# A change to a kernel

A Trainium2 kernel in raw Bass for eight cores. Each change is traced through the code before it is run; then its result is given, and at the end why.

## The inputs

From the reference program:

~~~python
D_MODEL = 1024
BATCH = 1
SEQ = 512
DEPTH = 1
N_META = 16
MLA_HEADS = 8
QK_NOPE_DIM = 128
QK_ROPE_DIM = 64
V_HEAD_DIM = 128
Q_LORA_RANK = 384
KV_LORA_RANK = 256
ROPE_THETA = 10000.0
Q_BLOCK = 128
SOFTMAX_SCALE = (QK_NOPE_DIM + QK_ROPE_DIM) ** -0.5
D_ATTN = MLA_HEADS * V_HEAD_DIM
SSM_HEADS = 16
SSM_HEAD_DIM = 64
SSM_GROUPS = 2
HEADS_PER_GROUP = SSM_HEADS // SSM_GROUPS
SSM_STATE = 128
SSM_CONV = 4
CHUNK = 128
D_SSM = SSM_HEADS * SSM_HEAD_DIM
D_XBC = D_SSM + 2 * SSM_GROUPS * SSM_STATE
D_MIX = D_ATTN + D_SSM
D_FF = 2816
FFN_CONV = 3
EPS = 1e-6
IN_SPLITS = (Q_LORA_RANK, KV_LORA_RANK, QK_ROPE_DIM, D_SSM, D_XBC, SSM_HEADS)
D_IN = sum(IN_SPLITS)
kernel_name = 'hymba_mla_ssd_convffn_layer'
_drawn_inputs = setup_inputs
def setup_inputs(seed: int = 0) -> dict:
    key = jax.random.key(seed)
    ks = jax.random.split(key, 26)
    f32 = jnp.float32
    def nrm(k, shape, scale):
        return scale * jax.random.normal(k, shape, f32)
    def gain(k, n):
        return 1.0 + 0.05 * jax.random.normal(k, (DEPTH, n), f32)
    dt0 = jnp.exp(jax.random.uniform(ks[17], (DEPTH, SSM_HEADS), f32, math.log(1e-3), math.log(1e-1)))
    return {
        'x': nrm(ks[0], (BATCH, SEQ, D_MODEL), 1.0),
        'meta_tokens': nrm(ks[1], (N_META, D_MODEL), 1.0),
        'norm_mix_pre': gain(ks[2], D_MODEL),
        'norm_mix_post': gain(ks[3], D_MODEL),
        'norm_ffn_pre': gain(ks[4], D_MODEL),
        'norm_ffn_post': gain(ks[5], D_MODEL),
        'w_in': nrm(ks[6], (DEPTH, D_MODEL, D_IN), D_MODEL ** -0.5),
        'q_a_norm': gain(ks[7], Q_LORA_RANK),
        'w_uq': nrm(ks[8], (DEPTH, Q_LORA_RANK, MLA_HEADS, QK_NOPE_DIM + QK_ROPE_DIM), Q_LORA_RANK ** -0.5),
        'kv_a_norm': gain(ks[9], KV_LORA_RANK),
        'w_ukv': nrm(ks[10], (DEPTH, KV_LORA_RANK, MLA_HEADS, QK_NOPE_DIM + V_HEAD_DIM), KV_LORA_RANK ** -0.5),
        'attn_out_norm': gain(ks[11], D_ATTN),
        'ssm_conv_w': nrm(ks[12], (DEPTH, SSM_CONV, D_XBC), SSM_CONV ** -0.5),
        'ssm_conv_b': nrm(ks[13], (DEPTH, D_XBC), 0.02),
        'ssm_dt_bias': dt0 + jnp.log(-jnp.expm1(-dt0)),
        'ssm_A_log': jnp.log(jax.random.uniform(ks[14], (DEPTH, SSM_HEADS), f32, 1.0, 16.0)),
        'ssm_D': 1.0 + 0.1 * jax.random.normal(ks[15], (DEPTH, SSM_HEADS), f32),
        'ssm_norm': gain(ks[16], D_SSM),
        'w_out': nrm(ks[18], (DEPTH, D_MIX, D_MODEL), D_MIX ** -0.5),
        'w_up': nrm(ks[19], (DEPTH, D_MODEL, 2 * D_FF), D_MODEL ** -0.5),
        'ffn_conv_w': nrm(ks[20], (DEPTH, FFN_CONV, 2 * D_FF), FFN_CONV ** -0.5),
        'ffn_conv_b': nrm(ks[21], (DEPTH, 2 * D_FF), 0.02),
        'w_down': nrm(ks[22], (DEPTH, D_FF, D_MODEL), D_FF ** -0.5),
    }
def setup_inputs(seed=0):
    import zlib
    import numpy as np
    out = dict(_drawn_inputs(seed))
    spreads = {}
    factors = {'ssm_conv_b': 3.247, 'ffn_conv_b': 3.312}
    for name, (base, spread) in spreads.items():
        noise = np.random.default_rng([zlib.crc32(name.encode()), seed]).standard_normal(out[name].shape)
        drawn = base * np.exp(spread * noise) if base else spread * noise
        out[name] = __import__('jax').numpy.asarray(drawn.astype(out[name].dtype))
    for name, factor in factors.items():
        out[name] = (out[name] * factor).astype(out[name].dtype)
    return out
~~~

## The kernel

This version passes the check below. Parts that the changes do not touch are left out, as marked.

~~~python
from contextlib import ExitStack
import concourse.bass as bass
import numpy as np
from concourse import mybir
F32 = mybir.dt.float32
F32R = mybir.dt.float32r
BF16 = mybir.dt.bfloat16
ALU = mybir.AluOpType
ACT = mybir.ActivationFunctionType
AX = mybir.AxisListType
P = 128
BANK = 512
CORES = 8
D, SEQ, META = 1024, 512, 16
TOK = META + SEQ
OWN = SEQ // CORES
HALO = 2
WIN = OWN + HALO
# ... lines 19 to 23 left out
KQ, KKV = R_Q // P, R_KV // P
SCALE = float(NOPE + ROPE) ** -0.5
SH, SP, GROUPS, STATE, TAPS = 16, 64, 2, 128, 4
# ... lines 27 to 29 left out
GC = HG * SP
# ... lines 31 to 33 left out
D_FF, FTAPS = 2816, 3
KF = D_FF // P
CF = 2 * KF
UPC = KF // 2
# ... lines 38 to 40 left out
CWIN = 70
# ... lines 42 to 57 left out
STREAM = (
    [("kd", KD * 80, True), ("kv0", D, True)]
    + [(f"q{i}", 2 * R_Q, True) for i in range(4)]
    + [("kv1", D, True)]
    + [("B0", D, True), ("B1", D, True)]
    + [("C0", D, True), ("C1", D, True)]
    + [(f"uq{i}", min(2, 9 - 2 * i) * BANK, False) for i in range(5)]
    + [(f"uk{i}", 4 * R_KV, False) for i in range(2)]
    + [(f"z{k}", D, True) for k in range(KD)]
    + [(f"uv{i}", 4 * KKV * DV, False) for i in range(2)]
# ... lines 68 to 74 stand in the diff
SPLIT_AT = {name: j for j, name in enumerate(SPLITS)}
SLOTS = 9
PARTS = 7
# ... lines 78 to 88 stand in the diff
        return i % SLOTS
    if i < FFN + EXTRA:
        return SLOTS + i - FFN
    turn = (i - FFN - EXTRA) % (SLOTS + EXTRA)
    return (FFN + turn) % SLOTS if turn < SLOTS else turn
def part_at(j):
    first = SPLIT_AT["up0"]
    if j < first:
        return j % PARTS
    turn = (j - first) % (PARTS + MORE)
    return PARTS + turn if turn < MORE else (first + turn - MORE) % PARTS
def before(place, i):
# ... lines 101 to 109 stand in the diff
def ffn_plan(c, i):
    return SPLIT_AT["up0"] + 4 * c + PARTS + min(c, 4) + i
def ahead(last, lead):
    last = min(last, len(SPLITS) - 1)
    return max(j for j in range(len(SPLITS)) if j <= last or AT[SPLITS[j]] <= AT[SPLITS[last]] + lead)
def upper_count(j):
    return sum(SPLITS[i] not in POOL_UPPER for i in range(j + 1))
def lower_count(j):
    return sum(on_pool(i) == on_pool(j) for i in range(j + 1))
def layer(nc, x_t, x_win, weights, vectors, skip, gains, cos, sin, rope_win, score_mask, y_t):
    with ExitStack() as ctx:
        def sem(name):
            return ctx.enter_context(nc.semaphore(name))
# ... lines 123 to 139 left out
        after = fixed("after", [P, P])
# ... lines 141 to 176 left out
        def at(name, shape, off, dt=F32):
            assert off * TB + size(shape, dt) <= POOL * TB, name
            return nc.alloc_sbuf_tensor_at(name, shape, dt, offset=pool0 + int(off * TB))
# ... lines 180 to 221 left out
        skip_d = at("skip_diagonal", [WIN, SH, WIN], 16)
        xs_tok = at("xs_tok", [WIN, D_SSM], 18)
        state = at("state", [P, D_SSM], 20)
        y_tm = at("y_tm", [WIN, D_SSM], 18)
        y_n = at("y_n", [WIN, D_SSM], 3)
# ... lines 227 to 240 stand in the diff
        h1 = late("h1", [WIN, D])
        h1_own = late("h1_own", [OWN, D])
        u_tm = [late(f"u_tm_{i}", [WIN, BANK]) for i in range(2)]
        cv = [late(f"ffn_conv_{i}", [P, 4, OWN]) for i in range(2)]
# ... lines 245 to 253 stand in the diff
        slots = [ring0 + i * 4 * D for i in range(SLOTS)] + [pool0 + (12 + 2 * e) * TB for e in range(EXTRA)]
        ring = [nc.alloc_sbuf_tensor_at(f"block_{i}", [P, D], F32, offset=o) for i, o in enumerate(slots)]
        kv_tok_hi = nc.alloc_sbuf_tensor_at("kv_tok_hi", [P, KEYT, R_KV], F32R, offset=o_more[0])
        probs_lo_end = nc.alloc_sbuf_tensor_at("probs_lo_end", [TOK - PAST * P, ROWS], F32R,
                                               offset=o_more[0] + 4 * KEYT * R_KV)
        assert 4 * (KEYT * R_KV + ROWS) <= 2 * 4 * D
        whi += [nc.alloc_sbuf_tensor_at(f"weights_hi_{PARTS + i}", [P, D], F32R, offset=o) for i, o in enumerate(o_more)]
        wlo = [nc.alloc_sbuf_tensor_at(f"weights_lo_{i}", [P, D], F32R, offset=o) for i, o in enumerate(slots)]
        ps = ctx.enter_context(nc.psum_tensor("ps", [P, 8, BANK], F32))
        s_x = [sem(f"x_landed_{k}") for k in range(KD)]
        s_vec, s_tab, s_xw, s_gain, s_h1_own, s_out = (
            sem(n) for n in ("vectors_landed", "tables_landed", "x_window_landed", "gains_landed", "h1_own_landed",
                             "out_written"))
        s_land = [sem(f"block_landed_{i}") for i in range(SLOTS + EXTRA)]
        s_used = sem("block_multiplied")
        s_hip = sem("upper_ready_pool")
        s_hi, s_lov, s_lop = sem("upper_ready"), sem("lower_ready_vector"), sem("lower_ready_pool")
        s_act, s_dve, s_pool = sem("scalar_steps"), sem("vector_steps"), sem("pool_steps")
        s_const = sem("constants_ready")
        s_ones = sem("ones_ready")
        s_xhi, s_xhia, s_xlo, s_sq, s_sqadd = (
            sem(n) for n in ("x_hi", "x_hi_scalar", "x_lo", "x_squared", "x_squares_added"))
        s_ss, s_rstd, s_rt, s_rtc = sem("x_square_sums"), sem("rstd"), sem("rstd_turned"), sem("rstd_t")
        s_evac = sem("tile_copied")
        s_dtx, s_dtl, s_dt, s_dtt, s_smt = (
            sem(n) for n in ("dt_biased", "dt_log", "dt_ready", "dt_turned", "dt_cols"))
        s_dtm, s_suf, s_wexp, s_wst = sem("dt_masked"), sem("decay_sums"), sem("decay_exps"), sem("state_weights")
        s_kswap, s_kpe = sem("k_pe_swapped"), sem("k_pe_ready")
        s_decm = sem("decays_times_cb")
        s_kvsum = sem("kv_squares_added")
        s_kvsq, s_kvss, s_rkv, s_kvt, s_kvturn, s_kvtok = (
            sem(n) for n in ("kv_squared", "kv_sums", "rstd_kv", "kv_t_ready", "kv_turned", "kv_tok_ready"))
        s_qn, s_qt, s_qnt = sem("q_normed"), sem("q_turned"), sem("q_t_ready")
        s_qrc, s_qpe, s_qturn, s_uqc = (
            sem(n) for n in ("q_rows_copied", "q_pe_rotated", "q_heads_turned", "q_heads_copied"))
        s_crow, s_cturn = sem("c_rows_copied"), sem("c_turned")
        s_qlc, s_qlhi, s_qllo = sem("q_lat_copied"), sem("q_lat_hi"), sem("q_lat_lo")
        s_kvhi, s_kvlo, s_kthi, s_ktlo = sem("kv_hi"), sem("kv_lo"), sem("kv_tok_hi"), sem("kv_tok_lo")
        s_plo = sem("probs_lo")
        s_S, s_max, s_exp, s_P, s_T, s_pt = (
            sem(n) for n in ("scores_ready", "max_ready", "exps_ready", "probs_ready", "probs_turned", "probs_t"))
        s_ztanh, s_zs = sem("z_tanh"), sem("z_silu")
        s_ol, s_olc = sem("o_lat_done"), sem("o_lat_copied")
        s_on, s_aturn, s_at, s_ahi, s_alo = (
            sem(n) for n in ("o_rows_normed", "o_turned", "attn_t", "attn_hi", "attn_lo"))
        s_conv, s_tanh, s_silu = sem("conv_done"), sem("conv_tanh"), sem("silu_ready")
        s_bturn, s_btok = sem("b_turned"), sem("b_tok_ready")
        s_xturn, s_xw_tok, s_xdte, s_st = (
            sem(n) for n in ("xs_turned", "xs_tok_copied", "xs_weighted", "state_done"))
        s_stc = sem("state_copied")
        s_amov, s_seg, s_dect, s_decx, s_dec2, s_skipd, s_cb, s_M = (
            sem(n) for n in ("acs_moving", "segments", "segments_subtracted", "decays", "decays_times_dt",
                             "skip_diagonal", "cb_ready", "mix_ready"))
# ... lines 307 to 322 stand in the diff
            slot, n = slot_of(name)
            return s_land[slot], 16 * (n + 1)
        def used(name):
            return s_used, AT[name] + 1
        def block_of(name):
            return ring[slot_of(name)[0]][:, 0:STREAM[AT[name]][1]]
# ... lines 329 to 339 left out
        TILES = [("kd", 80, WHOLE), ("kv0", P, WHOLE), ("kv1", P, WHOLE), ("B0", P, WHOLE), ("B1", P, WHOLE),
# ... lines 341 to 345 left out
        ST_SSQ, ST_RQ, ST_NM, ST_DEN, ST_RDEN, ST_Y, ST_TAIL, ST_LAST, ST_OSQ, ST_EPS = 0, 2, 4, 10, 16, 22, 30, 40, 50, 60
        eps = stat[:, ST_EPS:ST_EPS + 1]
        def col(c, n=P):
            return stat[0:n, c:c + 1]
        block = ctx.enter_context(nc.Block())
        @block.sync
        def _(sp):
            def load(i):
                name, n, _ = STREAM[i]
                slot = slot_at(i)
                if before(slot_at, i):
                    sp.wait_ge(s_used, before(slot_at, i)[-1] + 1)
                sp.dma_start(ring[slot][:, 0:n], weights[name]).then_inc(s_land[slot], 16)
            sp.dma_start(vec[:, :], vectors).then_inc(s_vec, 16)
            sp.dma_start(x32[:, 0, :], x_t[:, 0, :]).then_inc(s_x[0], 16)
            load(0)
            for k in range(1, KD):
                sp.dma_start(x32[:, k, :], x_t[:, k, :]).then_inc(s_x[k], 16)
            load(1)
            sp.dma_start(mask32[:, :], score_mask).then_inc(s_tab, 16)
            sp.dma_start(cos_t[:, :], cos).then_inc(s_tab, 16)
            sp.dma_start(sin_t[:, :], sin).then_inc(s_tab, 16)
            sp.dma_start(rope_q[:, :, :], rope_win).then_inc(s_tab, 16)
            sp.dma_start(skip_b[:, :], skip.broadcast_to([WIN, SH])).then_inc(s_tab, 16)
            for i in range(2, AT["xs0"]):
                load(i)
            sp.dma_start(xw[:, :], x_win).then_inc(s_xw, 16)
            for i in range(AT["xs0"], AT["out2"]):
                load(i)
            sp.wait_ge(s_alo, 1)
            for e in (0, 1, 5, 6):
                load(AT[f"up{e}"])
            for i in range(AT["out2"], AT["out4"]):
                load(i)
            sp.wait_ge(s_M, 1)
            load(AT["up2"])
# ... lines 382 to 388 stand in the diff
            load(AT["up4"])
            load(AT["up7"])
            sp.wait_ge(s_yn, GROUPS)
# ... lines 392 to 401 stand in the diff
            def step(ins):
                ins.then_inc(s_pool, 1)
                n[0] += 1
            def done():
                pool.wait_ge(s_pool, n[0])
            made = [0]
            def lower_upto(last, lead=LEAD):
                while made[0] <= ahead(last, lead):
                    j = made[0]
                    made[0] += 1
                    if on_pool(j):
                        w = STREAM[AT[SPLITS[j]]][1]
                        if SPLITS[j] in POOL_UPPER:
                            pool.wait_ge(*landed(SPLITS[j]))
                            pool.wait_ge(s_used, AT[SPLITS[before(part_at, j)[-1]]] + 1)
                            pool.tensor_copy(whi[part_at(j)][:, 0:w], block_of(SPLITS[j])).then_inc(s_hip, 1)
                            pool.wait_ge(s_hip, POOL_UPPER.index(SPLITS[j]) + 1)
                        else:
                            pool.wait_ge(s_hi, upper_count(j))
                        pool.tensor_tensor(lower_of(SPLITS[j]), block_of(SPLITS[j]),
                                           whi[part_at(j)][:, 0:w].bitcast(F32), ALU.subtract).then_inc(s_lop, 1)
            pool.memset(ones[:, :], 1.0).then_inc(s_ones, 1)
            pool.memset(col(ST_EPS), EPS).then_inc(s_ones, 1)
            for k in range(1, KD):
# ... lines 426 to 428 left out
                pool.tensor_tensor(sqsum[:, :], sqk[0][:, :] if k == 1 else sqsum[:, :], sqk[k][:, :],
                                   ALU.add).then_inc(s_sqadd, 1)
# ... lines 431 to 461 left out
            pool.tensor_tensor(kvsq[:, 0, :], kvsq[:, 0, :], kvsq[:, 1, :], ALU.add).then_inc(s_kvsum, 1)
# ... lines 463 to 470 left out
            pool.tensor_tensor(kv_lo[:, :, :], kv_t[:, :, :], kv_hi[:, :, :].bitcast(F32), ALU.subtract).then_inc(s_kvlo, 1)
# ... lines 472 to 474 left out
            lower_upto(SPLIT_AT["xs3"], 0)
            pool.wait_ge(s_ahi, 1)
            pool.tensor_tensor(attn_lo[:, :, :], attn_t[:, :, :], attn_hi[:, :, :].bitcast(F32), ALU.subtract)\
                .then_inc(s_alo, 1)
            pool.tensor_tensor(skip_d[:, :, :], over_h(ident[0:WIN, 0:WIN]), over_l(skip_b[:, :]), ALU.mult)\
                .then_inc(s_skipd, 1)
            lower_upto(SPLIT_AT["xs6"], 0)
# ... lines 482 to 492 stand in the diff
            sc = nc.scalar
            n = [0]
            def step(ins):
                ins.then_inc(s_act, 1)
                n[0] += 1
            def done():
                act.wait_ge(s_act, n[0])
            made = [0]
            def upper_upto(last, lead=LEAD):
                while made[0] <= ahead(last, lead):
                    j = made[0]
                    made[0] += 1
                    if SPLITS[j] in POOL_UPPER:
                        continue
                    w = STREAM[AT[SPLITS[j]]][1]
                    act.wait_ge(*landed(SPLITS[j]))
                    if before(part_at, j):
                        act.wait_ge(s_used, AT[SPLITS[before(part_at, j)[-1]]] + 1)
                    sc.activation(whi[part_at(j)][:, 0:w], block_of(SPLITS[j]), ACT.Copy).then_inc(s_hi, 1)
# ... lines 512 to 519 left out
            def rstd_of_parts(dst, last, bias, bias_ready, squared, signal):
                act.wait_ge(*bias_ready)
                act.wait_ge(*squared)
                step(sc.activation(dst, last, ACT.Ln, scale=1.0 / D, bias=bias))
                done()
                sc.activation(dst, dst, ACT.Exp, scale=-0.5).then_inc(signal, 1)
            sc.preload_act_table_set("natural_log_exp_and_others")
            act.wait_ge(s_vec, 16)
            for k in range(KD):
# ... lines 529 to 532 left out
                sc.activation(sqk[k][:, :], x32[:, k, :], ACT.Square).then_inc(s_sq, 1)
# ... lines 534 to 542 left out
            sc.activation(rstd_t[:, 1:2], ps[0:WIN, 6, 0:1], ACT.Copy, scale=0.5).then_inc(s_rtc, 1)
# ... lines 544 to 552 left out
            sc.activation(kvsq[:, 0, :], kvr[:, 0, :], ACT.Square).then_inc(s_kvsq, 1)
            upper_upto(SPLIT_AT["q3"])
            act.wait_ge(*used("q3"))
# ... lines 556 to 562 left out
            sc.activation(q_n[:, :], q_tm[:, :], ACT.Copy, scale=col(ST_RQ, WIN)).then_inc(s_qn, 1)
            act.wait_ge(s_evac, TILE["kv1"] + 1)
            sc.activation(kvsq[:, 1, :], kvr[:, 1, :], ACT.Square).then_inc(s_kvsq, 1)
# ... lines 566 to 570 left out
            sc.activation(smt[0:WIN, PAST, :], ps[0:WIN, 6, PAST * 48:KEYT * 48], ACT.Copy).then_inc(s_smt, 1)
# ... lines 572 to 654 left out
            act.wait_ge(*used("uv1"))
# ... lines 656 to 660 left out
            sc.activation(two(o_n[:, :]), o_rows, ACT.Copy, scale=col(ST_OSQ + 1, WIN)).then_inc(s_on, 1)
            upper_upto(SPLIT_AT["xs2"])
            sc.preload_act_table(ACT.Tanh)
            def xs_copies(m):
                act.wait_ge(s_xturn, m + 1)
                sc.activation(xs_tok[:, m * P:(m + 1) * P], ps[0:WIN, 5, 0:P], ACT.Copy).then_inc(s_xw_tok, 1)
            def state_copy(d):
                act.wait_ge(s_st, d + 1)
                sc.activation(state[:, 2 * d * P:2 * (d + 1) * P], ps[:, 6, 0:2 * P], ACT.Copy).then_inc(s_stc, 1)
            for m in range(XT + 2):
# ... lines 671 to 680 left out
                if m == 1:
                    act.wait_ge(s_at, 1)
                    sc.activation(attn_hi[:, :, :], attn_t[:, :, :], ACT.Copy).then_inc(s_ahi, 1)
# ... lines 684 to 688 left out
            for g in range(GROUPS):
                act.wait_ge(s_yg, g + 1)
                cols = slice(g * GC, (g + 1) * GC)
# ... lines 692 to 695 left out
                sc.activation(y_n[:, cols], y_tm[:, cols], ACT.Copy, scale=col(ST_Y + 2 + g, WIN)).then_inc(s_yn, 1)
                if g == 0:
                    upper_upto(SPLIT_AT["out7"])
            for g in range(GROUPS):
                act.wait_ge(s_ytc, g + 1)
                t = slice(4 * g, 4 * g + 4)
                sc.activation(ssm_hi[:, t, :], ssm_t[:, t, :], ACT.Copy).then_inc(s_shi, 1)
# ... lines 703 to 705 left out
            for half in range(2):
                act.wait_ge(*(used(f"out{2 * KD - 1}") if half else (s_mix, 1)))
                sc.activation(junk[:, half * BANK:(half + 1) * BANK], ps[0:WIN, 2 + half, :], ACT.Square,
                              accum_out=col(ST_TAIL + half, WIN)).then_inc(s_mixsq, 1)
# ... lines 710 to 712 left out
            for q in range(4):
                act.wait_ge(s_x2, q + 1)
                t = slice(2 * q, 2 * q + 2)
                sc.activation(x2hi[:, t, :], x2t[:, t, :], ACT.Copy).then_inc(s_x2hi, 1)
# ... lines 717 to 725 left out
            def u_copy(c):
                act.wait_ge(*used(f"up{4 * c + 3}"))
                act.wait_ge(s_rff, 1)
                if c >= 2:
                    act.wait_ge(s_ut, c - 1)
                sc.activation(u_tm[c % 2][:, :], ps[0:WIN, 4 + c % 2, :], ACT.Copy,
                              scale=col(ST_TAIL + 5, WIN)).then_inc(s_uc, 1)
            def value_tap(b):
                act.wait_ge(s_ut, b + 1)
                if b >= 2:
                    act.wait_ge(s_actf, b - 1)
                w, bias = V_FW + 2 * CF + KF + 2 * b, V_FB + KF + 2 * b
                sc.activation(cv[b % 2][:, 2, :], ps[:, 2 + b % 2, 2:2 + OWN], ACT.Identity, scale=vec[:, w:w + 1],
                              bias=vec[:, bias:bias + 1]).then_inc(s_vtap, 1)
            for c in range(UPC + 2):
                if c < UPC - 1:
# ... lines 742 to 786 stand in the diff
            ve = nc.vector
            n = [0]
            def step(ins):
                ins.then_inc(s_dve, 1)
                n[0] += 1
            def done():
                dve.wait_ge(s_dve, n[0])
            made = [0]
            def lower_upto(last, lead=LEAD):
                while made[0] <= ahead(last, lead):
                    j = made[0]
                    made[0] += 1
                    if not on_pool(j):
                        w = STREAM[AT[SPLITS[j]]][1]
                        dve.wait_ge(s_hi, upper_count(j))
                        ve.tensor_tensor(lower_of(SPLITS[j]), block_of(SPLITS[j]),
                                         whi[part_at(j)][:, 0:w].bitcast(F32), ALU.subtract).then_inc(s_lov, 1)
            def bias_of(dst, src, squared, signal):
                dve.wait_ge(squared, 1)
                ve.tensor_scalar(dst, src, 1.0 / D, EPS, ALU.mult, ALU.add).then_inc(signal, 1)
# ... lines 807 to 809 left out
            for k in range(KD):
# ... lines 811 to 817 left out
                ve.scalar_tensor_tensor(xlo[:, k, :], x32[:, k, :], vec[:, V_PRE + k:V_PRE + k + 1],
                                        xhi[:, k, :].bitcast(F32), ALU.mult, ALU.subtract).then_inc(s_xlo, 1)
# ... lines 820 to 823 left out
            dve.wait_ge(*used("kd"))
# ... lines 825 to 828 left out
            ve.tensor_scalar(dt_a[:, :], dt_a[:, :], vec[0:SH, V_DTB:V_DTB + 1], None, ALU.add).then_inc(s_dtx, 1)
            lower_upto(2)
            dve.wait_ge(*used("kv0"))
            ve.tensor_tensor(two(kvr[:, 0, :]), pair(1), two(rstd_b[:, :]), ALU.mult).then_inc(s_evac, 1)
            lower_upto(SPLIT_AT["B0"], 0)
            dve.wait_ge(*used("kv1"))
# ... lines 835 to 848 left out
            ve.tensor_tensor(kpe_t[:, :], kpe_t[:, :], ktmp[:, :], ALU.add).then_inc(s_kpe, 1)
            lower_upto(SPLIT_AT["C0"])
            def convolve(name):
# ... lines 852 to 856 left out
                dst = xpad[b][:, 0:CWIN] if window else two(xpad[b][:, TAPS - 1:TAPS - 1 + TOK])
# ... lines 858 to 862 left out
                else:
                    dve.wait_ge(*used(name))
                ve.tensor_tensor(dst, src, scale, ALU.mult).then_inc(s_evac, 1)
# ... lines 866 to 888 left out
            def silu(name):
                i = CONVS.index(name)
                w = WIN if name[0] == "C" else TOK
                dst = {"B": b_t, "C": c_t}[name[0]][:, int(name[1]), :] if name[0] in "BC" else conv[i % 2][:, :]
# ... lines 893 to 918 left out
            for b in range(2):
                half, other = slice(b * H2, (b + 1) * H2), slice((1 - b) * H2, (2 - b) * H2)
# ... lines 921 to 937 left out
            ve.tensor_tensor(dec[:, :, :].rearrange("p (b h) l -> p b h l", b=4),
                             ps[0:WIN, 4:8, 0:4 * WIN].rearrange("p b (h l) -> p b h l", l=WIN),
                             acs[:, 0, :].rearrange("p (b h) -> p b h", b=4).unsqueeze(3)
                             .broadcast_to([WIN, 4, 4, WIN]), ALU.subtract).then_inc(s_dect, 1)
            lower_upto(SPLIT_AT["z2"], 0)
            def probs_lower(r):
# ... lines 944 to 946 left out
                ve.tensor_tensor(probs_lo[:, :, q], ps[:, 4, 0:PAST * w].rearrange("p (t q) -> p t q", q=w),
                                 probs_t[:, 0:PAST, q].bitcast(F32), ALU.subtract).then_inc(s_plo, 1)
                ve.tensor_tensor(probs_lo_end[:, q], ps[0:k, 5, 0:w], probs_t[0:k, PAST, q].bitcast(F32), ALU.subtract)\
                    .then_inc(s_plo, 1)
            for r in range(RT):
# ... lines 952 to 955 left out
                ve.tensor_scalar(col(ST_NM + r, w), col(ST_NM + r, w), -SCALE, None, ALU.mult).then_inc(s_max, 1)
# ... lines 957 to 965 left out
                if r == 1:
                    dve.wait_ge(s_kthi, 2)
                    k = TOK - PAST * P
                    ve.tensor_tensor(kv_tok_lo[:, 0:PAST, :], kv_tok[:, 0:PAST, :], kv_tok_hi[:, 0:PAST, :].bitcast(F32),
                                     ALU.subtract).then_inc(s_ktlo, 1)
                    ve.tensor_tensor(kv_tok_lo[0:k, PAST, :], kv_tok[0:k, PAST, :], kv_tok_hi[0:k, PAST, :].bitcast(F32),
                                     ALU.subtract).then_inc(s_ktlo, 1)
            probs_lower(RT - 1)
            dve.wait_ge(s_ztanh, 1)
            ve.scalar_tensor_tensor(zs[:, :].rearrange("p (a b) -> p a b", a=2),
                                    zs[:, :].rearrange("p (a b) -> p a b", a=2), 1.0, ps[0:WIN, 6:8, :],
                                    ALU.add, ALU.mult).then_inc(s_zs, 1)
# ... lines 978 to 987 left out
            for m in range(XT + 1):
                lower_upto(SPLIT_AT["xs0"] + m + 2)
                if m < XT:
                    convolve(f"xs{m}")
                    if m == 1:
                        gain_a = vec[:, V_ATT:V_ATT + HEADS].rearrange("p (a h) -> p a h", a=2).unsqueeze(3)
                        dve.wait_ge(s_aturn, 1)
                        ve.tensor_tensor(attn_t[:, :, :].rearrange("p (a h) q -> p a h q", a=2),
                                         pair(3).rearrange("p a (h q) -> p a h q", q=WIN),
                                         gain_a.broadcast_to([P, 2, HEADS // 2, WIN]), ALU.mult).then_inc(s_at, 1)
# ... lines 998 to 1000 left out
                if m == 3:
                    dve.wait_ge(s_cb, 1)
                    dve.wait_ge(s_dec2, 1)
                    ve.tensor_tensor(dec[:, :, :].rearrange("p (g h) l -> p g h l", g=GROUPS),
                                     dec[:, :, :].rearrange("p (g h) l -> p g h l", g=GROUPS),
                                     ps[0:WIN, 7, 0:GROUPS * WIN].rearrange("p (g l) -> p g l", l=WIN).unsqueeze(2)
                                     .broadcast_to([WIN, GROUPS, HG, WIN]), ALU.mult).then_inc(s_decm, 1)
            for g in range(GROUPS):
                lower_upto(SPLIT_AT["out3"] + 2 * g)
                cols = slice(g * GC, (g + 1) * GC)
# ... lines 1011 to 1018 left out
                ve.scalar_tensor_tensor(y_tm[:, cols], zs[:, cols], rstd_t[:, 1:2], y_tm[:, cols], ALU.mult, ALU.mult)\
                    .then_inc(s_yg, 1)
            lower_upto(SPLIT_AT["out7"])
            for g in range(GROUPS):
                t = slice(4 * g, 4 * g + 4)
                dve.wait_ge(s_yt, g + 1)
                ve.tensor_tensor(ssm_t[:, t, :], ps[:, 4 + g, 0:4 * WIN].rearrange("p (t q) -> p t q", q=WIN),
                                 vec[:, V_SN + 4 * g:V_SN + 4 * g + 4].unsqueeze(2).broadcast_to([P, 4, WIN]), ALU.mult)\
                    .then_inc(s_ytc, 1)
                dve.wait_ge(s_shi, g + 1)
                ve.tensor_tensor(ssm_lo[:, t, :], ssm_t[:, t, :], ssm_hi[:, t, :].bitcast(F32), ALU.subtract)\
                    .then_inc(s_slo, 1)
                lower_upto(SPLIT_AT["out9"] + g)
            lower_upto(SPLIT_AT["up3"], 0)
            dve.wait_ge(s_gain, 16)
            dve.wait_ge(s_xw, 16)
            for half in range(2):
                cols = slice(half * BANK, (half + 1) * BANK)
                dve.wait_ge(s_mixsq, half + 1)
                step(ve.tensor_tensor(mix_n[:, cols], ps[0:WIN, 2 + half, :], gain_b[:, 0, cols], ALU.mult))
                if half == 0:
                    bias_of(col(ST_TAIL + 2, WIN), col(ST_TAIL, WIN), s_mixsq, s_mixb)
            dve.wait_ge(s_rpost, 1)
            done()
            def residual(q):
                cols = slice(q * D // 4, (q + 1) * D // 4)
                ve.scalar_tensor_tensor(h1[:, cols], mix_n[:, cols], col(ST_TAIL + 3, WIN), xw[:, cols], ALU.mult,
                                        ALU.add).then_inc(s_h1, 1)
            def ffn_in(q):
                dve.wait_ge(s_h1t, q + 1)
                ve.tensor_tensor(x2t[:, 2 * q:2 * q + 2, :],
                                 ps[:, X2_BANKS[q], 0:2 * WIN].rearrange("p (t q) -> p t q", q=WIN),
                                 vec[:, V_FF + 2 * q:V_FF + 2 * q + 2].unsqueeze(2).broadcast_to([P, 2, WIN]),
                                 ALU.mult).then_inc(s_x2, 1)
            def ffn_in_lower(q):
                t = slice(2 * q, 2 * q + 2)
                dve.wait_ge(s_x2hi, q + 1)
                ve.tensor_tensor(x2lo[:, t, :], x2t[:, t, :], x2hi[:, t, :].bitcast(F32), ALU.subtract)\
# ... lines 1057 to 1068 left out
            def ffn_chunk(b):
                dve.wait_ge(s_ut, b + 1)
                if b >= 2:
                    dve.wait_ge(s_actf, b - 1)
                src, dst = (ps[:, 6 + b % 2, :], ps[:, 2 + b % 2, :]), cv[b % 2]
                for t in (2, 1, 0):
                    for i in (0, 1, 3) if t == 2 else range(4):
# ... lines 1076 to 1078 left out
                        else:
                            w = vec[:, V_FW + t * CF + KF + j:V_FW + t * CF + KF + j + 1]
                            bias = vec[:, V_FB + KF + j:V_FB + KF + j + 1]
                        if t == 2 and i == 3:
                            dve.wait_ge(s_vtap, b + 1)
                        x = src[i // 2][:, i % 2 * WIN + t:i % 2 * WIN + t + OWN]
                        if t == 2:
                            ins = ve.tensor_scalar(dst[:, i, :], x, w, bias, ALU.mult, ALU.add)
                        else:
                            ins = ve.scalar_tensor_tensor(dst[:, i, :], x, w, dst[:, i, :], ALU.mult, ALU.add)
                        if t == 0 and i == 3:
                            ins.then_inc(s_fconv, 1)
                        else:
                            step(ins)
# ... lines 1093 to 1158 stand in the diff
        def _(pe):
            mm = nc.tensor.matmul
            def split_ready(name):
                j = SPLIT_AT[name]
                pe.wait_ge(s_lop if on_pool(j) else s_lov, lower_count(j))
                return whi[part_at(j)], lower_of(name)
            def turn(out_ap, in_ap, k):
                return nc.tensor.transpose(out_ap, in_ap, ident[0:k, 0:k])
            def tile(name, follow_x=False):
                n = TILE[name]
                _, m, halves = TILES[n]
                hi, lo = split_ready(name)
                for k in range(KD):
                    if follow_x:
                        pe.wait_ge(s_xlo, k + 1)
                    for h, (c0, c1) in enumerate(halves):
                        out = ps[0:m, 2 * (n % 2) + h, 0:c1 - c0]
# ... lines 1176 to 1179 left out
                ins.then_inc(s_used, 1)
# ... lines 1181 to 1186 left out
            HALVES = (slice(0, BANK), slice(BANK, 2 * BANK))
# ... lines 1188 to 1195 left out
            for i in range(4):
                hi, lo = split_ready(f"q{i}")
# ... lines 1198 to 1201 left out
                ins.then_inc(s_used, 1)
            pe.wait_ge(s_rstd, 1)
            mm(ps[0:WIN, 6, 0:1], rstd_b[0:1, win], ones[0:1, 0:1], start=True, stop=True).then_inc(s_rt, 1)
# ... lines 1205 to 1229 left out
            for i in range(2):
                hi, lo = split_ready(f"C{i}")
# ... lines 1232 to 1235 left out
                ins.then_inc(s_used, 1)
# ... lines 1237 to 1253 left out
            for i in range(5):
# ... lines 1255 to 1263 left out
                for c in range(min(2, 9 - chunk)):
                    bank, k = (7, 4, 5)[chunk // KQ], chunk % KQ
# ... lines 1266 to 1316 left out
            def z_rows(k):
                hi, lo = split_ready(f"z{k}")
# ... lines 1319 to 1385 left out
            def attn_out(k):
                hi, lo = split_ready(f"out{k}")
# ... lines 1388 to 1449 left out
            for k in range(KD, 2 * KD - 2):
                if k % 4 == 0:
                    pe.wait_ge(s_slo, (k - KD) // 4 + 1)
                hi, lo = split_ready(f"out{k}")
                rows_by([ps[0:WIN, 2, :], ps[0:WIN, 3, :]], ssm_hi[:, k - KD, :], ssm_lo[:, k - KD, :], hi, lo, HALVES,
                        False, False).then_inc(s_used, 1)
            for half in range(2):
                for k in range(2 * KD - 2, 2 * KD):
                    hi, lo = split_ready(f"out{k}")
                    ins = rows_by([ps[0:WIN, 2 + half, :]], ssm_hi[:, k - KD, :], ssm_lo[:, k - KD, :], hi, lo,
                                  [HALVES[half]], False, k == 2 * KD - 1)
                    if half:
                        ins.then_inc(s_used, 1)
                if half == 0:
                    ins.then_inc(s_mix, 1)
# ... lines 1465 to 1472 left out
            def turn_u(c):
                pe.wait_ge(s_uc, c + 1)
                if c >= 2:
                    pe.wait_ge(s_fconv, c - 1)
# ... lines 1477 to 1479 left out
                ins.then_inc(s_ut, 1)
            for c in range(UPC):
                for i in range(4):
                    if c == 0:
                        pe.wait_ge(s_x2lo, i + 1)
                    if c >= 2 and i == 0:
                        pe.wait_ge(s_uc, c - 1)
                    hi, lo = split_ready(f"up{4 * c + i}")
                    for kk in range(2):
                        k = 2 * i + kk
                        ins = rows_by([ps[0:WIN, 4 + c % 2, :]], x2hi[:, k, :], x2lo[:, k, :], hi, lo, [HALVES[kk]],
                                      k == 0, k == KD - 1)
                    ins.then_inc(s_used, 1)
                    if c == 0 and i < 2:
# ... lines 1494 to 1518 stand in the diff
    ang = inv[:, None] * np.arange(TOK, dtype=f)[None, :]
    c, s = np.cos(ang).astype(f), np.sin(ang).astype(f)
    return np.concatenate([c, c]), np.concatenate([-s, s])
def columns(v):
# ... lines 1523 to 1525 left out
def weight_blocks(w_in, w_uq, w_ukv, w_out, w_up, w_down):
# ... lines 1527 to 1532 left out
    for c, name in enumerate(names):
# ... lines 1534 to 1560 left out
def kernel(x, meta_tokens, norm_mix_pre, norm_mix_post, norm_ffn_pre, norm_ffn_post, w_in, q_a_norm, w_uq, kv_a_norm,
# ... lines 1562 to 1574 left out
    gains = np.concatenate([np.asarray(norm_mix_post), np.asarray(norm_ffn_post)])
# ... lines 1576 to 1606 left out
~~~

## The check

Each version is built for the chip and then run in the instruction-level simulator with its race detector on. The run must end, and the outputs must be finite and agree with the reference within bounds. A version can fail by a data race, a semaphore race, a deadlock, NaN or inf, wrong values, a read of memory that it has not written, or a refusal by the build. The simulator fills memory that was never written with NaN and refuses most reads of bytes that still belong to an earlier tile. The race detector takes semaphore waits and drains, with what follows from them, as order. Queue order serves between TensorE's matmuls and transposes, except in the row-tile case below; on another engine it does not order a compute instruction's write after an earlier compute instruction's read, whatever the distance. It also counts as data races, when nothing orders them, two engines on one PSUM bank and 32-partition quadrant, reads included; two matmuls from different row tiles of one tiling mode into one bank and quadrant; and two Pool instructions in which different Q7 cores both read or both write the same 16 partitions, the cores being counted from each operand's start partition. A wait on an engine's compute instruction covers its earlier compute instructions. Most reads of SBUF or PSUM bytes last written under another tensor's name are refused, padding included.

## Change 1, to the kernel above

~~~diff
--- before.py
+++ after.py
@@ -68,7 +68,7 @@
     + [(f"xs{m}", D, True) for m in range(XT)]
     + [(f"out{k}", D, True) for k in range(2 * KD)]
     + [(f"up{i}", D, True) for i in range(4 * UPC)]
-    + [(f"dn{j}", D, True) for j in range(KF)]
+    + [(f"dn{j}", D, False) for j in range(KF)]
 )
 AT = {name: i for i, (name, _, _) in enumerate(STREAM)}
 SPLITS = [name for name, _, split in STREAM if split]
@@ -78,11 +78,8 @@
 EXTRA = 8
 MORE = 5
 FFN = AT["up0"]
-POOL_ACT = 8
 X2_BANKS = (6, 7, 0, 1)
-PIECES = ((0, 0, 512), (1, 512, 768), (5, 768, 1024))
 POOL_UPPER = ("up5", "up7")
-LAST = 4
 LEAD = 4
 def slot_at(i):
     if i < FFN:
@@ -101,9 +98,6 @@
     return [b for b in range(i) if place(b) == place(i)]
 def on_pool(j):
     name = SPLITS[j]
-    if name.startswith("dn"):
-        i = j - SPLIT_AT["dn0"]
-        return i in (0, 1, 2, 5, 7, 8, 10, 11, 12, 15, 19)
     if name.startswith("up"):
         return int(name[2:]) % 2 == 1
     return name.startswith("xs") or (j > SPLIT_AT["z0"] and (j % 3 == 2 if name[0] in "zo" else j % 2 == 1))
@@ -227,14 +221,14 @@
         ssm_t = at("ssm_t", [P, XT, WIN], 5)
         ssm_hi = at("ssm_hi", [P, XT, WIN], 6, F32R)
         ssm_lo = at("ssm_lo", [P, XT, WIN], 7, F32R)
-        gain_b = at("gain_post_and_last", [WIN, 2, D], 8)
+        gain_b = at("gain_post_and_last", [P, 2, D], 8)
         off = [o_x]
         def late(name, shape, dt=F32):
             t = nc.alloc_sbuf_tensor_at(name, shape, dt, offset=off[0])
             off[0] += (size(shape, dt) + 63) // 64 * 64
             assert off[0] <= o_x_end
             return t
-        act2 = late("act_parts", [P, KF, 2 * OWN], F32R)
+        act = late("act", [P, KF, OWN])
         x2t = late("x2_t", [P, KD, WIN])
         x2hi = late("x2_hi", [P, KD, WIN], F32R)
         x2lo = late("x2_lo", [P, KD, WIN], F32R)
@@ -245,9 +239,6 @@
         mix_n = at("mix_n", [WIN, D], 0)
         junk = at("junk", [WIN, D], 2)
         th = [at(f"ffn_tanh_{i}", [P, 2, OWN], 4 + i / 2) for i in range(2)]
-        act_f = [at(f"act_{i}", [P, 2, OWN], 5 + i / 2) for i in range(2)]
-        y_sum = at("y_sum", [OWN, D], 6)
-        fold = at("fold", [OWN, D], 0)
         y_out = at("y_out", [OWN, D], 4)
         ring0 = top[0]
         assert ring0 + SLOTS * 4 * D <= nc.sbuf_usable_end, (ring0, nc.sbuf_usable_end)
@@ -307,16 +298,15 @@
         s_ydiag, s_yo, s_yg, s_yn, s_yt, s_ytc, s_shi, s_slo = (
             sem(n) for n in ("y_diag", "y_off_scaled", "y_gated", "y_normed", "y_turned",
                              "ssm_t", "ssm_hi", "ssm_lo"))
-        s_mix, s_mixsq, s_mixb, s_down, s_ysq2, s_yb = (
-            sem(n) for n in ("mix_half_done", "mix_squared", "mix_bias", "down_piece_done", "y_piece_squared", "y_bias"))
+        s_mix, s_mixsq, s_mixb, s_ysq2, s_yb = (
+            sem(n) for n in ("mix_half_done", "mix_squared", "mix_bias", "y_half_squared", "y_bias"))
         s_rpost, s_h1, s_rff, s_h1t, s_x2, s_x2hi, s_x2lo = (
             sem(n) for n in ("rstd_post", "h1_ready", "rstd_ffn", "h1_turned", "x2_t", "x2_hi",
                              "x2_lo"))
-        s_uc, s_ut, s_fconv, s_fth, s_actf, s_acthi, s_actlo = (
-            sem(n) for n in ("u_copied", "u_turned", "ffn_conv", "ffn_tanh", "act_ready", "act_hi", "act_lo"))
+        s_uc, s_ut, s_fconv, s_fth, s_actf = (
+            sem(n) for n in ("u_copied", "u_turned", "ffn_conv", "ffn_tanh", "act_ready"))
         s_vtap = sem("value_tap")
-        s_fold, s_ysum, s_rlast, s_y = (
-            sem(n) for n in ("fold_copied", "y_summed", "rstd_last", "y_out_ready"))
+        s_rlast, s_y = sem("rstd_last"), sem("y_out_ready")
         def slot_of(name):
             return slot_at(AT[name]), len(before(slot_at, AT[name]))
         def landed(name):
@@ -382,7 +372,7 @@
             for i in range(AT["out4"], AT["out8"]):
                 load(i)
             sp.wait_ge(s_alo, 1)
-            sp.dma_start(gain_b[:, :, :], gains.unsqueeze(0).broadcast_to([WIN, 2, D])).then_inc(s_gain, 16)
+            sp.dma_start(gain_b[:, :, :], gains.unsqueeze(0).broadcast_to([P, 2, D])).then_inc(s_gain, 16)
             for i in range(AT["out8"], AT["up0"]):
                 load(i)
             sp.wait_ge(s_ydiag, GROUPS)
@@ -392,10 +382,11 @@
             load(AT["up3"])
             for i in range(AT["up8"], len(STREAM)):
                 load(i)
-            for p, (_, c0, c1) in enumerate(PIECES):
-                sp.wait_ge(s_y, p + 1)
-                sp.dma_start(y_t[:, c0:c1], y_out[:, c0:c1]).then_inc(s_out, 16)
-            sp.wait_ge(s_out, 16 * len(PIECES))
+            for half in range(2):
+                cols = slice(half * BANK, (half + 1) * BANK)
+                sp.wait_ge(s_y, half + 1)
+                sp.dma_start(y_t[:, cols], y_out[:, cols]).then_inc(s_out, 16)
+            sp.wait_ge(s_out, 16 * 2)
         @block.gpsimd
         def _(pool):
             n = [0]
@@ -482,11 +473,6 @@
             pool.wait_ge(s_skipd, 1)
             pool.wait_ge(s_decm, 1)
             pool.tensor_tensor(dec[:, :, :], dec[:, :, :], skip_d[:, :, :], ALU.add).then_inc(s_M, 1)
-            for b in range(POOL_ACT):
-                lower_upto(ffn_plan(b + 2, 2), 0)
-                pool.wait_ge(s_acthi, b + 1)
-                pool.tensor_tensor(act2[:, 2 * b:2 * b + 2, OWN:], act_f[b % 2][:, :, :],
-                                   act2[:, 2 * b:2 * b + 2, 0:OWN].bitcast(F32), ALU.subtract).then_inc(s_actlo, 1)
             lower_upto(len(SPLITS) - 1)
         @block.scalar
         def _(act):
@@ -742,45 +728,26 @@
                     upper_upto(ffn_plan(c, 2), 0)
                     u_copy(c)
                     upper_upto(ffn_plan(c, 1), 0)
-                if c >= 2:
-                    b = c - 2
-                    if c == UPC:
-                        upper_upto(SPLIT_AT["dn10"], 0)
-                    act.wait_ge(s_actf, b + 1)
-                    sc.activation(act2[:, 2 * b:2 * b + 2, 0:OWN], act_f[b % 2][:, :, :], ACT.Copy).then_inc(s_acthi, 1)
                 if 1 <= c <= UPC:
                     b = c - 1
                     value_tap(b)
                     if c == UPC - 2:
-                        upper_upto(SPLIT_AT["dn7"], 0)
+                        upper_upto(len(SPLITS) - 1)
                         u_copy(UPC - 1)
                     if c < UPC:
                         upper_upto(ffn_plan(c, 5 if c < UPC - 1 else 3), 0)
-                    else:
-                        upper_upto(SPLIT_AT["dn14"], 0)
                     act.wait_ge(s_fconv, b + 1)
                     if b >= 2:
                         act.wait_ge(s_actf, b - 1)
                     sc.activation(th[b % 2][:, :, :], cv[b % 2][:, 0:2, :], ACT.Tanh).then_inc(s_fth, 1)
             upper_upto(len(SPLITS) - 1)
             sc.preload_act_table_set("natural_log_exp_and_others")
-            def fold_piece(p):
-                bank, c0, c1 = PIECES[p]
-                act.wait_ge(*((s_down, p + 1) if p < 2 else used(f"dn{KF - 1}")))
-                sc.activation(fold[:, c0:c1], ps[OWN:2 * OWN, bank, 0:c1 - c0], ACT.Copy).then_inc(s_fold, 1)
-            def square_piece(p):
-                act.wait_ge(s_ysum, p + 1)
-                _, c0, c1 = PIECES[p]
-                sc.activation(junk[0:OWN, c0:c1], y_sum[:, c0:c1], ACT.Square, accum_out=col(ST_LAST + p, OWN))\
-                    .then_inc(s_ysq2, 1)
-            done()
-            fold_piece(0)
-            fold_piece(1)
-            square_piece(0)
-            fold_piece(2)
-            square_piece(1)
-            square_piece(2)
-            rstd_of_parts(col(ST_LAST + 4, OWN), col(ST_LAST + 2, OWN), col(ST_LAST + 3, OWN), (s_yb, 2), (s_ysq2, 3),
+            done()
+            act.wait_ge(*used(f"dn{KF - 1}"))
+            for half in range(2):
+                sc.activation(junk[0:OWN, half * BANK:(half + 1) * BANK], ps[half * OWN:(half + 1) * OWN, half, :],
+                              ACT.Square, accum_out=col(ST_LAST + half, OWN)).then_inc(s_ysq2, 1)
+            rstd_of_parts(col(ST_LAST + 4, OWN), col(ST_LAST + 1, OWN), col(ST_LAST + 3, OWN), (s_yb, 1), (s_ysq2, 2),
                           s_rlast)
         @block.vector
         def _(dve):
@@ -1093,66 +1060,30 @@
                     if t:
                         done()
             def gate(b):
-                dst = cv[b % 2]
+                dst, out = cv[b % 2], act[:, 2 * b:2 * b + 2, :]
                 dve.wait_ge(s_fth, b + 1)
-                if b >= 2:
-                    dve.wait_ge(s_acthi, b - 1)
-                    dve.wait_ge(s_actlo, b - 1)
                 dve.wait_ge(s_fconv, b + 1)
-                step(ve.scalar_tensor_tensor(act_f[b % 2][:, :, :], th[b % 2][:, :, :], 1.0, dst[:, 0:2, :], ALU.add,
-                                             ALU.mult))
+                step(ve.scalar_tensor_tensor(out, th[b % 2][:, :, :], 1.0, dst[:, 0:2, :], ALU.add, ALU.mult))
                 done()
-                ve.tensor_tensor(act_f[b % 2][:, :, :], act_f[b % 2][:, :, :], dst[:, 2:4, :], ALU.mult)\
-                    .then_inc(s_actf, 1)
-            def act_lower(b):
-                if b == POOL_ACT:
-                    dve.wait_ge(s_actlo, POOL_ACT)
-                dve.wait_ge(s_acthi, b + 1)
-                ve.tensor_tensor(act2[:, 2 * b:2 * b + 2, OWN:], act_f[b % 2][:, :, :],
-                                 act2[:, 2 * b:2 * b + 2, 0:OWN].bitcast(F32), ALU.subtract).then_inc(s_actlo, 1)
-            for c in range(UPC + 2):
+                ve.tensor_tensor(out, out, dst[:, 2:4, :], ALU.mult).then_inc(s_actf, 1)
+            for c in range(UPC + 1):
                 if c < UPC - 1:
                     lower_upto(ffn_plan(c, 2), 0)
-                    if c >= 2 and c - 2 >= POOL_ACT:
-                        act_lower(c - 2)
-                if c == UPC:
-                    lower_upto(SPLIT_AT["dn6"], 0)
-                if 1 <= c <= UPC:
+                if c:
                     ffn_chunk(c - 1)
-                    if c < UPC - 1:
-                        lower_upto(ffn_plan(c, 4), 0)
-                    if c >= UPC - 1:
-                        act_lower(c - 2)
-                        lower_upto(SPLIT_AT["dn5" if c < UPC else "dn10"], 0)
+                    lower_upto(ffn_plan(c, 4), 0)
                     gate(c - 1)
-                    if c >= UPC - 1:
-                        lower_upto(SPLIT_AT["dn10" if c < UPC else "dn17"], 0)
-            act_lower(UPC - 1)
-            lower_upto(len(SPLITS) - 1)
-            def add_parts(p):
-                bank, c0, c1 = PIECES[p]
-                dve.wait_ge(s_fold, p + 1)
-                ve.tensor_tensor(y_sum[:, c0:c1], ps[0:OWN, bank, 0:c1 - c0], fold[:, c0:c1], ALU.add).then_inc(s_ysum, 1)
-            def gain_piece(p):
-                _, c0, c1 = PIECES[p]
-                dve.wait_ge(s_ysum, p + 1)
-                step(ve.tensor_tensor(y_out[:, c0:c1], y_sum[:, c0:c1], gain_b[0:OWN, 1, c0:c1], ALU.mult))
-            add_parts(0)
-            add_parts(1)
-            gain_piece(0)
-            add_parts(2)
-            bias_of(col(ST_LAST + 3, OWN), col(ST_LAST, OWN), s_ysq2, s_yb)
-            gain_piece(1)
-            dve.wait_ge(s_ysq2, 2)
-            dve.wait_ge(s_yb, 1)
-            ve.scalar_tensor_tensor(col(ST_LAST + 3, OWN), col(ST_LAST + 1, OWN), 1.0 / D, col(ST_LAST + 3, OWN), ALU.mult,
-                                    ALU.add).then_inc(s_yb, 1)
-            gain_piece(2)
+            dve.wait_ge(*used(f"dn{KF - 1}"))
+            for half in range(2):
+                cols, r = slice(half * BANK, (half + 1) * BANK), slice(half * OWN, (half + 1) * OWN)
+                step(ve.tensor_tensor(y_out[:, cols], ps[r, half, :], gain_b[r, 1, cols], ALU.mult))
+                if half == 0:
+                    bias_of(col(ST_LAST + 3, OWN), col(ST_LAST, OWN), s_ysq2, s_yb)
             dve.wait_ge(s_rlast, 1)
             dve.wait_ge(s_h1_own, 16)
             done()
-            for _, c0, c1 in PIECES:
-                cols = slice(c0, c1)
+            for half in range(2):
+                cols = slice(half * BANK, (half + 1) * BANK)
                 ve.scalar_tensor_tensor(y_out[:, cols], y_out[:, cols], col(ST_LAST + 4, OWN), h1_own[:, cols], ALU.mult,
                                         ALU.add).then_inc(s_y, 1)
         @block.tensor
@@ -1494,25 +1425,18 @@
                         turn_h1(i + 2)
                 if c:
                     turn_u(c - 1)
-            def down(j, pieces):
-                if j % 2 == 0:
-                    pe.wait_ge(s_actlo, j // 2 + 1)
-                hi, lo = split_ready(f"dn{j}")
-                for bank, c0, c1 in pieces:
-                    mm(ps[:, bank, 0:c1 - c0], act2[:, j, :], hi[:, c0:c1], start=j == 0, stop=False)
-                    ins = mm(ps[:, bank, 0:c1 - c0], act2[:, j, :], lo[:, c0:c1], start=False, stop=j == KF - 1)
-                return ins
-            for j in range(KF - LAST):
+            def down(j):
+                pe.wait_ge(s_actf, j // 2 + 1)
+                pe.wait_ge(*landed(f"dn{j}"))
+                w = block_of(f"dn{j}")
+                for half in range(2):
+                    ins = mm(ps[half * OWN:(half + 1) * OWN, half, :], act[:, j, :], w[:, HALVES[half]], start=j == 0,
+                             stop=j == KF - 1)
+                ins.then_inc(s_used, 1)
+            for j in range(KF):
                 if j == 2:
                     turn_u(UPC - 1)
-                down(j, PIECES).then_inc(s_used, 1)
-            for piece in PIECES:
-                for j in range(KF - LAST, KF):
-                    ins = down(j, (piece,))
-                    if piece == PIECES[-1]:
-                        ins.then_inc(s_used, 1)
-                if piece != PIECES[-1]:
-                    ins.then_inc(s_down, 1)
+                down(j)
 def rope_tables(dim, theta=10000.0):
     f = np.float32
     inv = (f(theta) ** (-np.arange(0, dim, 2, dtype=f) / f(dim))).astype(f)
~~~

### Trace

1. Hunks, in the diff's order.
- STREAM: `dn0..dn21` lose the split flag, so `SPLITS` ends at `up43`.
- `POOL_ACT`, `PIECES`, `LAST` and the `dn` branch of `on_pool` go.
- `gain_b`: from `[WIN, 2, D]` to `[P, 2, D]` at offset 8. `act2` (F32R) becomes `act` `[P, KF, OWN]` F32. `act_f`, `y_sum` and `fold` go.
- Semaphores `s_down`, `s_acthi`, `s_actlo`, `s_fold` and `s_ysum` go.
- SP: the gains broadcast covers 128 partitions; the output leaves in two halves.
- Pool: the loop over `POOL_ACT` goes.
- Scalar: the `act2` upper copies go; the tail squares PSUM banks 0 and 1.
- Vector: `gate` writes `act`; the tail multiplies PSUM banks 0 and 1 by `gain_b`.
- Tensor: `down(j)` is a plain F32 matmul, half 0 in bank 0 partitions 0-63, half 1 in bank 1 partitions 64-127.

2. Does the shorter `SPLITS` break the plans? `ffn_plan(9, 4)` is `up0 + 36 + 7 + 4 + 4` = up0+51, past up43, and `ahead` clamps with `min(last, len(SPLITS) - 1)`. `on_pool` is asked only for names in `SPLITS`. Remaining uses of removed names: the scalar and vector `dn` bounds are deleted with their lines. Closed.

3. Can the FFN loop deadlock? Trip c=9 on ACT: `value_tap(8)`, then `upper_upto(len(SPLITS) - 1)`. up43's part returns after 12 blocks, so it needs up31 used (chunk 7); its ring slot returns after 17, so it needs up26 used. Both come before chunk 9. Then `u_copy(10)` needs up43 used, which needs the lower parts. DVE at c=9 does `ffn_chunk(8)`, then lowers everything, and only then `gate(8)`, which waits for the tanh behind `u_copy(10)`. Pool lowers odd blocks with no activation wait. PE's chunk 10 waits `s_uc` >= 9, met by the copy of chunk 8. At c=10 and c=11 the turns come from `turn_u(9)` in the loop and `turn_u(10)` at j=2, which of `act` needs only blocks 0 and 1 (`s_actf` >= 1) before it. No cycle.

4. Who writes `act` before `down` reads? `gate(b)` writes columns 2b and 2b+1 twice with `done()` between, then `.then_inc(s_actf, 1)`. `down(j)` waits `s_actf >= j // 2 + 1`: j=0 gives 1, j=10 gives 6, j=21 gives 11. `gate` runs for b=0..10, so 11 is reached. Size: KF*OWN*4 = 5632 bytes against the former 11264, so the `late` area shrinks. The name `act` is shadowed only inside the scalar block, where the tensor is not used. Closed.

5. Is the `down` matmul legal? Stationary `act[:, j, :]` is [128, 64] F32, moving is [128, 512] F32, and each output is 512 fp32 in one bank. Output partitions start at 0 and 64, a column tile start that the Trainium skill's TensorE page permits. Both use all rows, so no row tile differs. Each bank is opened with `start=j == 0` at j=0 and is added to until j=21. The transposes at j=2 feed `ffn_chunk(10)`, which reads banks 6 and 2, so they do not touch banks 0 and 1. `x2` turns used banks 0 and 1 earlier, read by `ffn_in` before `s_x2lo`, on which PE waited. Closed. The landing wait is `landed(f"dn{j}")`, and `s_used` increments once per block, in stream order.

6. `gain_b` as `[P, 2, D]`: the bytes per partition stay 8192, only more partitions are written. SP still waits `s_alo` >= 1. In the tail the new read `gain_b[r, 1, cols]` with r = 64..127 is covered by the wider broadcast. Output `y_out[:, cols]` has 64 partitions, `ps[r, half, :]` 64, `gain_b[r, ...]` 64: shapes agree.

The other reader of `gain_b` is in an unchanged part of the vector block: `step(ve.tensor_tensor(mix_n[:, cols], ps[0:WIN, 2 + half, :], gain_b[:, 0, cols], ALU.mult))`. `mix_n` is `[WIN, D]`, so the output is [66, 512]. `ps[0:WIN, ...]` is [66, 512]. `gain_b[:, 0, cols]` followed the tensor's shape: before it was [66, 512], now it is [128, 512]. Does any hunk slice it? The vector hunks start at the scalar tail and at `gate`; none touches this line. So one elementwise instruction gets operands of 66, 66 and 128 partitions. The Trainium skill's SBUF page says that an instruction carries a single `num_active_channels` count, so these three operands cannot be expressed as one instruction as written. This is a build-time operand mismatch, met when the vector block is traced.

7. The tail on PSUM. ACT: `act.wait_ge(*used(f"dn{KF - 1}"))`, then `sc.activation(junk..., ps[half * OWN:(half + 1) * OWN, half, :], ACT.Square, ...)`. DVE: `dve.wait_ge(*used(f"dn{KF - 1}"))`, then `ve.tensor_tensor(y_out[:, cols], ps[r, half, :], ...)`. Is anything between the two half-0 reads? Both wait only for the last `down`. ACT reads bank 0, quadrants 0 and 1; DVE reads the same bank and quadrants. For half 1, DVE has waited `s_ysq2` >= 1 inside `bias_of`, which covers only ACT's first square; ACT's second square and DVE's second multiply both use bank 1, quadrants 2 and 3. In the mixer tail `dve.wait_ge(s_mixsq, half + 1)` orders the same pair; here no such wait stands. The Trainium skill's PSUM page counts reads against reads as a collision. This is a race on every schedule, but it needs a kernel that builds.

8. Further values: `bias_of(..., col(ST_LAST), s_ysq2, s_yb)` gives sum0/D + EPS; `rstd_of_parts` adds `col(ST_LAST + 1)`/D with `s_yb` >= 1 and `s_ysq2` >= 2. The total is right. `s_y` reaches 2, and SP waits 1 and 2, then `s_out` 32. `y_out` overlays `th`, whose last reader, `gate(10)`, precedes the last `down`. Closed.

9. Weighing: two faults. The unordered reads of banks 0 and 1 by ACT and DVE would be a data race in simulation. The `gain_b[:, 0, cols]` operand with 128 partitions beside 66-partition operands arises earlier, while the kernel is being built, and does not depend on a schedule. The forecast is a refusal by the build over that mismatched operand; if the builder let it through, the bank race would follow.

Verdict before the run: the build refuses it (chance of passing: 3 in 100).

### Result

The version was refused by the build.

~~~text
AssertionError: tensor_tensor partition size mismatch: AP[0] has 66 partitions, AP[2] has 128 partitions
  line 1527, in kernel: layer(nc, dram["x_t_d"], dram["x_win_d"], {name: dram[f"w_{name}_d"] for name in blocks}, dram["vectors_d"],
  line 752, in layer: @block.vector
  line 1005, in _: step(ve.tensor_tensor(mix_n[:, cols], ps[0:WIN, 2 + half, :], gain_b[:, 0, cols], ALU.mult))
~~~

## Trying a fix

Step 6 found this fault: AP[0], `mix_n`, has 66 partitions, and AP[2], `gain_b[:, 0, cols]`, has 128. The cure is a `0:WIN` slice. Step 7's unordered reads of banks 0 and 1 also stand; each multiply has to wait for its square through `s_ysq2`.

~~~diff
--- before.py
+++ after.py
@@ -1003,5 +1003,5 @@
                 cols = slice(half * BANK, (half + 1) * BANK)
                 dve.wait_ge(s_mixsq, half + 1)
-                step(ve.tensor_tensor(mix_n[:, cols], ps[0:WIN, 2 + half, :], gain_b[:, 0, cols], ALU.mult))
+                step(ve.tensor_tensor(mix_n[:, cols], ps[0:WIN, 2 + half, :], gain_b[0:WIN, 0, cols], ALU.mult))
                 if half == 0:
                     bias_of(col(ST_TAIL + 2, WIN), col(ST_TAIL, WIN), s_mixsq, s_mixb)
@@ -1077,4 +1077,5 @@
             for half in range(2):
                 cols, r = slice(half * BANK, (half + 1) * BANK), slice(half * OWN, (half + 1) * OWN)
+                dve.wait_ge(s_ysq2, half + 1)
                 step(ve.tensor_tensor(y_out[:, cols], ps[r, half, :], gain_b[r, 1, cols], ALU.mult))
                 if half == 0:
~~~

All three mixer operands then have 66 partitions, while the tail keeps its 128-row gains. `s_ysq2` reaches 2 without any vector step behind the squares, so the new waits at 1 and 2 cannot deadlock, and each bank is read by one engine at a time. What remains is the wider gains transfer over rows 66 to 127, whose earlier users are in left-out lines, and the shifted `late` tensors. A pass is likely. Chance of passing: 82 in 100.

The patched version passed the check.

The pass confirms the `0:WIN` slice and agrees with the new waits. No run tested the waits alone or showed the bank race; the patched version was not run on a chip. It cures both faults. "each multiply has to wait for its square" is stricter than the rule: an order between the two reads in either direction would do. "without any vector step behind the squares" is false: `used(f"dn{KF - 1}")` rests on `gate`. No tail vector step is behind them. Rows 66 to 127 were a guess at left-out lines.

## Why change 1 failed

The deciding rule is that all operands of a `tensor_tensor` span the same number of partitions; it comes from the message. Before the change the bare `:` was legal, because `gain_b` itself had WIN partitions.

The tail's rule is the check's: two engines on one PSUM bank and quadrant need an order, reads included. The failing version was never run, so no message bears on that fault.

On a chip. The build refuses this version, so no program exists and nothing reaches a chip.

The trace in hindsight. The forecast was right, and step 6 decided it. One detail of step 3 is false: at c=9 VectorE has nothing left to lower after `ffn_chunk(8)`, because `lower_upto(ffn_plan(7, 4), 0)` at c=7 already reaches up0 + 28 + 7 + 4 + 4, which is up43. This lowering comes earlier than the step says, but ScalarE makes the upper parts it waits for at c=7 too, in `upper_upto(ffn_plan(7, 5), 0)` before the tanh, so the finding of no cycle stands.

Step 7's second fault agrees with the code: ScalarE and VectorE read bank 0 unordered in half 0 and bank 1 unordered in half 1. No run showed it, since the build stopped first. The patched version does not have it: `dve.wait_ge(s_ysq2, half + 1)` puts each multiply after the square of the same half.

The pass of the patched version agrees in simulation with steps 3, 4 and 5 on deadlock, `act` and the `down` matmuls, code that it keeps. It settles nothing about the chip.

To carry over. When a change alters the partition count of a tensor, look up every unchanged line that slices it with a bare `:` on the partition axis, and recount that operand against the others in its instruction.
